# A change to a kernel

A Trainium2 kernel in raw Bass. Each change is traced through the code before it is run; then its result is given, and at the end why.

## The inputs

From the reference program:

~~~python
D_MODEL = 1024
BATCH = 1
SEQ = 1024
DEPTH = 1
DEC_BATCH = 8
DEC_SEQ = 1
PAST_LEN = 2048
PAGE_SIZE = 128
NSA_HEADS = 8
NSA_KV_HEADS = 2
NSA_GROUP = NSA_HEADS // NSA_KV_HEADS
HEAD_DIM = 64
ROPE_DIM = HEAD_DIM // 4
ROPE_THETA = 500000.0
CMP_BLOCK = 32
CMP_STRIDE = 16
SEL_BLOCK = 64
SEL_TOPN = 16
WINDOW = 512
Q_BLOCK = 128
FORCE_BONUS = 1000.0
N_NSA_ROWS = 4
DN_HEADS = 4
DN_HEAD_DIM = 128
DN_WIDTH = DN_HEADS * DN_HEAD_DIM
DN_CONV = 4
DN_CHUNK = 64
N_GROUPS = 4
EXPERTS_PER_GROUP = 8
N_EXPERTS = N_GROUPS * EXPERTS_PER_GROUP
TOP_K = 2
D_EXPERT = 512
MOE_BLOCK = 128
EPS = 1e-6
NSA_Q_COLS = NSA_HEADS * HEAD_DIM
NSA_KV_COLS = NSA_KV_HEADS * HEAD_DIM
SPLIT_SIZES = (NSA_Q_COLS,) + (NSA_KV_COLS,) * 6 + (NSA_HEADS * 3, 3 * DN_WIDTH, DN_HEADS, DN_HEADS, DN_WIDTH, D_MODEL, D_MODEL)
IN_COLS = sum(SPLIT_SIZES)
kernel_name = 'hybrid_nsa_gdn_hmoe_step'
~~~

The reference program's inputs, by name, type and shape:

~~~text
x_prompt: float32 [1, 1024, 1024]
x_sample: float32 [8, 1, 1024]
cache_nsa: float32 [1, 160, 128, 4, 2, 64]
page_table: int32 [8, 16]
state_win: float32 [1, 8, 512, 2, 2, 64]
state_dn_conv: float32 [1, 8, 3, 1536]
state_dn_S: float32 [1, 8, 4, 128, 128]
norm_mix: float32 [1, 1024]
w_in: float32 [1, 1024, 5408]
q_norm: float32 [1, 64]
k_norm: float32 [1, 3, 64]
cmp_pos: float32 [1, 2, 32, 64]
w_cmp: float32 [1, 2, 32, 64, 64]
dn_conv_w: float32 [1, 4, 1536]
dn_A_log: float32 [1, 4]
dn_dt_bias: float32 [1, 4]
dn_norm: float32 [1, 128]
w_proj_a: float32 [1, 512, 1024]
w_proj_b: float32 [1, 512, 1024]
w_out: float32 [1, 1024, 1024]
norm_ffn: float32 [1, 1024]
w_router_g: float32 [1, 1024, 4]
b_router_g: float32 [1, 4]
w_router_e: float32 [1, 1024, 32]
b_router_e: float32 [1, 32]
w_gate: float32 [1, 32, 1024, 512]
w_up: float32 [1, 32, 1024, 512]
w_down: float32 [1, 32, 512, 1024]
~~~

## The kernel

This version passes the check below. Parts that the changes do not touch are left out, as marked.

~~~python
from contextlib import ExitStack
import numpy as np
import concourse.bass as bass
from concourse import mybir
F32 = mybir.dt.float32
I32 = mybir.dt.int32
ALU = mybir.AluOpType
ACT = mybir.ActivationFunctionType
AX = mybir.AxisListType
P = 128
D = 1024
KD = D // P
TP = 1024
TS = 8
TT = TP + TS
NT = TP // P
PAST = 2048
# ... lines 18 to 20 left out
NH, NKV, HD = 8, 2, 64
ROT = 8
DH, DD = 4, 128
DW = DH * DD
NE, NG, EPG = 32, 4, 8
# ... lines 26 to 35 left out
QKV0, AB0, Z0, MA0, MB0 = 1304, 2840, 2848, 3360, 4384
RAB, RZ, RW = 1304, 1312, 1824
def constants():
    cols, where, at = [], {}, 0
# ... lines 40 to 89 left out
    def at(self, name, offset, shape, dt=F32):
        self.n += 1
        return self.nc.alloc_sbuf_tensor_at(f"{name}_{self.n}", shape, dt, offset=offset)
# ... lines 93 to 96 left out
        def sem(name):
            self.made.append(self.nc.alloc_semaphore(prefix + name))
            return self.made[-1]
# ... lines 100 to 104 left out
class Region:
    def __init__(self, L, start, end):
        self.L, self.start, self.end = L, start, end
    def __call__(self, name, shape, dt=F32):
        size = int(np.prod(shape[1:])) * (2 if dt == mybir.dt.bfloat16 else 4)
        r = self.L.at(name, self.start, shape, dt)
        self.start += (size + 31) // 32 * 32
        assert self.start <= self.end, (name, self.start, self.end)
        return r
BASE = 16512
A_HT = BASE
A_CONST = A_HT + KD * TT * 4
A_OB = A_CONST + ((CONST.shape[1] * 4 + 31) // 32) * 32
A_R = A_OB + DH * TT * 4
A_RS = A_R + NT * RW * 4
A_DN = A_RS + RW * 4
A_OA = A_DN + 12 * TT * 4
A_FREE = A_OA + DH * TT * 4
# ... lines 123 to 127 left out
A_W = A_R + (NT + 1) * D * 4
A_SMALL = A_END - 4096
A_OS = A_SMALL - 2048
def block_norm(nc, L, PS, C, x_p, x_s, gain, hT):
    ctx = ExitStack()
    with ctx:
        sem = L.signals.named("")
        x_loaded = [sem(f"n_x_loaded{i}") for i in range(3)]
        gain_loaded, squares_done, rs_ready, xn_ready, tp_done, ht_done, dve_step = map(
            sem, ("n_gain_loaded", "n_squares_done", "n_rs_ready", "n_xn_ready", "n_tp_done", "n_ht_done", "n_dve_step"))
        x = L.at("x", A_R, [P, 3, D])
        junk = L.at("junk", A_R + 12288, [P, D])
        xn = L.at("xn", A_R + 16384, [P, 2, D])
        ss = L.at("ss", A_R + 24576, [P, 16])
        rs = L.at("rs", A_R + 24576 + 64, [P, 16])
        g = L.at("gain", A_R + 24576 + 128, [P, KD])
        rows = [P] * NT + [TS]
# ... lines 145 to 199 left out
        self.engine, self.semaphore, self.n = engine, semaphore, 0
# ... lines 201 to 204 left out
def block_project(nc, L, PS, C, w_in, hT, R, Rs, dnT, state_conv, conv_w, A_log, dt_bias, q_norm, k_norm, state_win, ab_p, ab_s,
                  out_conv_p, out_conv_s, kv_p, kv_s, win_p, win_s):
    NC = 12
    NR = 4 + 3 * TS
    ctx = ExitStack()
    with ctx:
        sem = L.signals.named("p_")
        w_loaded = [sem(f"w_loaded{i}") for i in range(2)]
        mm_done, act_copied = sem("mm"), sem("act_copied")
        rows_loaded, rows_tp, tail_tp, tail_copied, conv_done, silu_done, sq_done, sum_done, sum_copied, root_done, bcast_done, unit_done = map(
            sem, ("rows_loaded", "rows_tp", "tail_tp", "tail_copied", "conv", "silu", "sq", "sum", "sum_copied", "root", "bcast", "unit"))
        par_loaded, gain_loaded, act_step, dve_step, qsq_done, qss_done, mean_done, r_done, gain_ready, x_done, xg_done, rope_done, stored = map(
            sem, ("par_loaded", "gain_loaded", "act_step", "dve_step", "qsq", "qss", "mean", "r", "gain", "x", "xg", "rope", "stored"))
        w = [L.at("w0", A_OB, [P, KD, 512]), L.at("w1", A_OA, [P, KD, 512])]
        wv = w_in.rearrange("(k p) n -> p k n", p=P)
        F = Region(L, A_FREE, A_END - 512)
        acc = F("conv_acc", [P, 2, TT])
        rows = L.at("conv_rows", A_FREE, [NR, NC * P])
# ... lines 223 to 226 left out
        ss, mean, r = (F("q_" + n, [P, NT + 1, 12]) for n in ("ss", "mean", "r"))
        par, y, z = F("decay_par", [P, 8]), F("decay_y", [P, NT, 4]), F("decay_z", [P, NT, 4])
        taps = F("conv_taps", [P, NC, NR])
        sq = F("q_sq", [P, 2, 12, HD])
# ... lines 231 to 235 left out
        for c, (pieces, at) in enumerate(loads):
# ... lines 237 to 255 left out
        Z = 6
# ... lines 257 to 304 left out
                    ins = nc.tensor.transpose(PS[4][:, c * NR:(c + 1) * NR], rows[0:NR, c * P:(c + 1) * P], C["ident"][0:NR, 0:NR])
# ... lines 306 to 311 left out
                    ins = nc.tensor.transpose(PS[7][0:3 + TS, x * P:(x + 1) * P], dnT[:, 4 * j + x, TP - 3:TT], C["ident"])
# ... lines 313 to 329 left out
                        ins = nc.tensor.matmul(out[:, t * P:(t + 1) * P], rn[:, k:k + 1].to_broadcast([P, P]), C["ident"], start=True, stop=True)
                else:
                    ins = nc.tensor.matmul(out[:, 0:TS], rn[0:TS, 64 + c:65 + c].to_broadcast([TS, P]), C["ident"][0:TS, 0:TS], start=True, stop=True)
# ... lines 333 to 503 left out
def block_delta(nc, L, PS, C, dnT, ab, S_out):
    ctx = ExitStack()
    with ctx:
        sem = L.signals.named("g_")
# ... lines 508 to 510 left out
        first_tp, wT_done, wT_copied, vnew_done, vnew_copied, o_done, qs_scaled, s_done, s_ready = map(
# ... lines 512 to 517 left out
        B = [t("B0", H4), t("B1", H4)]
# ... lines 519 to 537 left out
        def _(pe):
# ... lines 539 to 545 left out
            def rows(c):
                if c >= 2:
                    pe.wait_ge(vnew_copied, c - 1)
                    pe.wait_ge(qs_scaled, c - 1)
                for h in heads:
                    nc.tensor.transpose(PS[0][:, hs[h]], dnT[:, 4 + h, tok(c)], C["ident"])
                for h in heads:
                    ins = nc.tensor.transpose(PS[1][:, hs[h]], dnT[:, 8 + h, tok(c)], C["ident"])
                ins.then_inc(rows_tp, 1)
# ... lines 555 to 567 left out
                    ins = nc.tensor.transpose(PS[3][:, hs[h]], Bf[:, h, :], C["ident"])
# ... lines 569 to 656 left out
                    ins = nc.gpsimd.tensor_tensor(TU[c % 2][:, half, 0], bc2(C["ident"]), Bf[:, 2 * half:2 * half + 2, :], ALU.subtract)
# ... lines 658 to 701 left out
                    ins = nc.vector.scalar_tensor_tensor(TU[i][:, half, 1], v4(PS[3])[:, 2 * half:2 * half + 2, :], -1.0, bc2(C["ident"]), ALU.mult, ALU.add)
# ... lines 703 to 737 left out
        def _(act):
            def exps(c, d):
# ... lines 740 to 745 left out
                Dm, bias, scale = ((D1, gcol[i], -1.0), (D2, ngcol[i], 1.0))[d]
# ... lines 747 to 782 left out
def block_delta_sample(nc, L, PS, C, state_S, dnT, ab_s, Os, S_out):
    ctx = ExitStack()
    with ctx:
        sem = L.signals.named("e_")
        S_loaded = sem("S_loaded")
        S_stored = [sem("S_stored0"), sem("S_stored1")]
        diag_done, row_done, row_ready, kS_done, v_ready, vdiag_done, vb_done, T1_done, S_ready, o_done, o_copied, otp_done, dve_step = map(
# ... lines 790 to 816 left out
                nc.gpsimd.tensor_tensor(rdiag[:, i], C["ident"][0:TS, 0:TS].unsqueeze(1).to_broadcast([TS, DH, TS]),
                                        ab_s[0:TS, 0, 4 * i:4 * i + 4].unsqueeze(2).to_broadcast([TS, DH, TS]), ALU.mult).then_inc(diag_done, 1)
# ... lines 819 to 822 left out
                nc.gpsimd.tensor_tensor(diag[:, b % 2], C["ident"].unsqueeze(1).to_broadcast([P, DH, P]),
                                        vn[:, :, b].unsqueeze(2).to_broadcast([P, DH, P]), ALU.mult).then_inc(vdiag_done, 1)
# ... lines 825 to 848 left out
                ins = nc.tensor.transpose(PS[4][0:TS, h * P:(h + 1) * P], oT[:, h, :], C["ident"])
# ... lines 850 to 879 left out
def block_gate_compress(nc, L, PS, C, dnT, Os, R, Rs, dn_norm, obT, gates_p, gates_s, qT, kT, cmp_pos, w_cmp, cpos, kv_cmp):
    ctx = ExitStack()
    with ctx:
        sem = L.signals.named("h_")
        gain_loaded, silu_done, zg_done, sq_done, ss_done, mean_done, r_done, y_done, y_tp_done, ob_copied, dve_step = map(
            sem, ("gain", "silu", "zg", "sq", "ss", "mean", "r", "y", "y_tp", "ob_copied", "dve_step"))
        qk_tp_done, q_copied, k_copied = map(sem, ("qk_tp", "q_copied", "k_copied"))
        pos_loaded, pos_tp, pos_copied, w_loaded, half_done, x_copied, kv_done, c_done, c_copied, twin_ready = map(
            sem, ("pos_loaded", "pos_tp", "pos_copied", "w_loaded", "half", "x_copied", "kv", "c", "c_copied", "twin"))
        Wg = L.at("h_wg", A_OA, [P, 2, 16, 2, 64])
        T = Region(L, A_FREE, A_OS)
        sq, y, gain = T("h_sq", [P, 2, DH, P]), T("h_y", [P, 2, DH, P]), T("h_gain", [P, P])
        ss, mean, r = (T("h_" + s, [P, NT + 1, DH]) for s in ("ss", "mean", "r"))
# ... lines 893 to 938 left out
            nc.vector.tensor_tensor(twin[:, :], C["ident"][:, 0:64], C["ident"][:, 64:P], ALU.add).then_inc(twin_ready, 1)
# ... lines 940 to 971 left out
        def _(pe):
# ... lines 973 to 976 left out
                    ins = nc.tensor.transpose(PS[2 * (c % 2)][:, j * P:j * P + n], x[:, j * P:(j + 1) * P], C["ident"][0:n, 0:n])
# ... lines 978 to 981 left out
                    ins = nc.tensor.transpose(PS[2 * (c % 2) + 1][:, j * P:j * P + n], x[:, at:at + P], C["ident"][0:n, 0:n])
                ins.then_inc(qk_tp_done, 1)
            pe.wait_ge(pos_loaded, 32)
            nc.tensor.transpose(PS[6][:, 0:32], pos[:, :], C["ident"][0:32, 0:32]).then_inc(pos_tp, 1)
            pe.wait_ge(w_loaded, 128)
            pe.wait_ge(k_copied, NT + 1)
            for i in range(2):
                for l in range(16):
                    for g in range(2):
                        rows = slice(64 * g, 64 * g + 64)
# ... lines 992 to 995 left out
            for i in range(2):
                for l in range(16):
                    for a in range(2):
                        rows = slice(64 * a, 64 * a + 64)
# ... lines 1000 to 1010 left out
                    ins = nc.tensor.transpose(PS[c % 2][:, h * P:h * P + n], y[0:n, c % 2, h, :], C["ident"][0:n, 0:n])
# ... lines 1012 to 1028 left out
def block_cmp_norm(nc, L, PS, C, k_gain, n, B, kc, kcT, base, end, bank=0):
    ctx = ExitStack()
    with ctx:
        sem = L.signals.named(f"r{B}_")
        loaded, mean_done, r_done, k_ready, tp_done, copied, dve_step = map(sem, ("loaded", "mean", "r", "k_ready", "tp", "copied", "dve_step"))
        T = Region(L, base, end)
        gain = T("r_gain", [P, HD])
        sq = T("r_sq", [P, 2 * B, HD])
        mean, r = T("r_mean", [P, 2 * B]), T("r_r", [P, 2 * B])
# ... lines 1038 to 1075 left out
                nc.tensor.transpose(PS[bank + s % 2][:, 0:n], kc[:, s, :], C["ident"][0:n, 0:n]).then_inc(tp_done, 1)
def block_attend_prompt(nc, L, PS, C, qT, kT, kcT, kv_cmp, R, gates, oaT):
# ... lines 1078 to 1080 left out
    with ctx:
        sem = L.signals.named("a_")
        s_done, max_done, exp_done, sc_ready, tp_done, act_pt, dve_pt, pv_done, fin_done, o_done, dve_step, pool_step = map(
            sem, ("s", "max", "exp", "sc", "tp", "act_pt", "dve_pt", "pv", "fin", "o", "dve_step", "pool_step"))
        T = Region(L, A_MID - 2 * TT * 4, A_OA)
# ... lines 1086 to 1111 left out
        def at(i, branch, k):
            return (CMP, SEL + k * P, WINB + (k - window(i)) * P)[branch]
# ... lines 1114 to 1137 left out
        def _(pe):
            def score(u, k):
# ... lines 1140 to 1142 left out
                for piece in seg[k]:
# ... lines 1144 to 1146 left out
                    for part in piece:
# ... lines 1148 to 1157 left out
                        for g in range(2):
                            rows = slice(64 * g, 64 * g + 64)
# ... lines 1160 to 1163 left out
                                ins = nc.tensor.matmul(s[:, g, c:c + cols], C["ident"], mask, start=False, stop=(m == len(masks) - 1))
                    ins.then_inc(s_done, 1)
                    n += 1
            def turn(f):
# ... lines 1168 to 1181 left out
                        ins = nc.tensor.transpose(bank[0:keys, x * P:(x + 1) * P], Pb[u % 2][:, g, at:at + keys], C["ident"])
                ins.then_inc(tp_done, 1)
# ... lines 1184 to 1211 left out
        def copy_quad(engine, f):
            u, k, n, quad = stream[f]
            engine.wait_ge(tp_done, f + 1)
# ... lines 1215 to 1230 left out
        def _(dve):
# ... lines 1232 to 1250 left out
            def scales(u):
                i, j = units[u]
                dve.wait_ge(exp_done, piece_base[u + 1])
                if u >= 2:
                    dve.wait_ge(tp_done, last_of_unit[u - 2] + 1)
# ... lines 1256 to 1264 left out
            def finish(u):
# ... lines 1266 to 1268 left out
                if u >= 2:
                    dve.wait_ge(o_done, u - 1)
# ... lines 1271 to 1286 left out
        def _(pool):
            for u, (i, j) in enumerate(units):
# ... lines 1289 to 1292 left out
                nc.gpsimd.tensor_tensor(o, o, t[:, 2 * P:3 * P], ALU.add).then_inc(o_done, 1)
        @block.scalar
        def _(act):
            def exps(u, k):
# ... lines 1297 to 1299 left out
                if u >= 2:
                    act.wait_ge(tp_done, last_of_unit[u - 2] + 1)
                    act.wait_ge(sc_ready, u - 1)
                seen = 0
                for piece in seg[k]:
# ... lines 1305 to 1308 left out
                    for part in piece:
                        branch, a, k0, tiles, col = part
                        c0, c, w, o = stat(branch, 0), stat(branch, a), width(part), at(i, branch, k0)
                        for g in range(2):
                            ins = nc.scalar.activation(Pb[u % 2][:, g, o:o + w], S[n % 2][:, g, col:col + w], ACT.Exp,
                                                       bias=nmax[:, u % 2, c0 + g:c0 + g + 1], accum_out=total[:, u % 2, c + g:c + g + 1])
# ... lines 1315 to 1325 left out
def block_window_keys(nc, L, PS, C, state_win, page_table, qT, kT, gates_s, qbd, snew, g64, pages, sw):
    ctx = ExitStack()
    with ctx:
        sem = L.signals.named("w_")
        zeroed, qbd_ready, loaded, other_loaded, tp_done, act_copied, dve_copied, s_done, new_done = map(
            sem, ("zeroed", "qbd", "loaded", "other_loaded", "tp", "act_copied", "dve_copied", "s", "new"))
# ... lines 1332 to 1335 left out
        def _(sp):
            for b in range(TS):
                sp.dma_start(kw[:, b], state_win[b, :, 0:P].rearrange("(t p) c -> p t c", p=P)).then_inc(loaded, 16)
            sp.dma_start(pages[:, :], page_table.rearrange("(a b) n -> a (b n)", a=1)).then_inc(other_loaded, 16)
            sp.dma_start(g64[:, :], gates_s[:, :].rearrange("b (h i) -> b h i", i=3)).then_inc(other_loaded, 16)
            sp.wait_ge(other_loaded, 32)
        @block.gpsimd
        def _(pool):
            nc.gpsimd.memset(qbd[:, :, :], 0.0).then_inc(zeroed, 1)
            pool.wait_ge(zeroed, 1)
# ... lines 1346 to 1350 left out
        def _(pe):
            pe.wait_ge(loaded, 16 * TS)
            for b in range(TS):
# ... lines 1354 to 1356 left out
                    ins = nc.tensor.transpose(PS[b % 4][:, t * P:(t + 1) * P], kw[:, b, t, :], C["ident"])
                ins.then_inc(tp_done, 1)
# ... lines 1359 to 1366 left out
        def _(act):
            for b in range(0, TS, 2):
                act.wait_ge(tp_done, b + 1)
                nc.scalar.copy(kwT[:, b, :], PS[b % 4]).then_inc(act_copied, 1)
        @block.vector
        def _(dve):
            for b in range(1, TS, 2):
                dve.wait_ge(tp_done, b + 1)
                nc.vector.tensor_copy(kwT[:, b, :], PS[b % 4]).then_inc(dve_copied, 1)
            dve.wait_ge(s_done, 1)
            nc.vector.tensor_copy(snew[:, :], PS[5][0:64, 0:2]).then_inc(new_done, 1)
# ... lines 1378 to 1380 left out
def block_cache_keys(nc, L, PS, C, cache, pages, w_cmp, cpos, qbd, kcs, vcs):
    HP = NPAGE // 2
    ctx = ExitStack()
    with ctx:
        sem = L.signals.named("k_")
        loaded = [sem(f"loaded{i}") for i in range(3)]
        twin_ready, w_loaded, tp_done, act_copied, dve_copied, half_done, x_act, x_dve, s_done, kv_done, c_copied = map(
            sem, ("twin", "w_loaded", "tp", "act_copied", "dve_copied", "half", "x_act", "x_dve", "s", "kv", "c_copied"))
        X_ = Region(L, A_R, A_RS)
        W = X_("k_w", [P, 2, 8, 2, 64])
# ... lines 1391 to 1393 left out
        Y = Region(L, A_DN + 36864, A_OA - 2080)
        X = Y("k_X", [P, 4, P])
# ... lines 1396 to 1399 left out
        def copies(engine, parity, done):
            def copy(b, n):
                half, q = n // 6, n % 6
                engine.wait_ge(tp_done, QS * b + n + 1)
                src = PS[4 + n % 2]
                put = nc.scalar.copy if parity == 0 else nc.vector.tensor_copy
                at = 1024 * half + 512 * (q % 2)
                if b >= 2:
                    engine.wait_ge(half_done if q < 4 else s_done, b - 1)
                if q < 4:
                    s = src.rearrange("p (h q t) -> p t q h", q=8, t=2)
                    for g in range(2):
                        for t in range(2):
                            ins = put(T2[b % 2][64 * t:64 * t + 64, q // 2, g, :, at // 16:at // 16 + 32], s[64 * g:64 * g + 64, t])
                else:
                    ins = put(T3[b % 2][:, at:at + 512], src)
                ins.then_inc(done, 1)
            def halves(b):
# ... lines 1418 to 1421 left out
                if parity == 0:
                    nc.scalar.copy(X[64:P, :, 0:NCS], v[64:P, :, 1:NCS + 1]).then_inc(x_act, 1)
                else:
                    nc.vector.tensor_copy(X[0:64, :, 0:NCS], v[0:64, :, 0:NCS]).then_inc(x_dve, 1)
            def sums(b):
                engine.wait_ge(kv_done, b + 1)
                nc.vector.tensor_tensor(kcs[0:NCS, b, :], PS[7][0:NCS, 0:P], cpos[0:NCS, 0, :], ALU.add).then_inc(c_copied, 1)
                nc.vector.tensor_tensor(vcs[0:NCS, b, :], PS[7][0:NCS, P:2 * P], cpos[0:NCS, 1, :], ALU.add).then_inc(c_copied, 1)
# ... lines 1430 to 1442 left out
        def _(sp):
            for s, (b, half) in enumerate(steps):
                if s >= 3:
                    sp.wait_ge(tp_done, 6 * (s - 2))
                for p in range(HP):
                    page = sp.value_load(pages[0:1, NPAGE * b + HP * half + p:NPAGE * b + HP * half + p + 1], min_val=0, max_val=cache.shape[0] - 1)
                    sp.dma_start(stage[s % 3][:, p], cache[bass.ds(page, 1), :, 0:3 * P].rearrange("a t (i c) -> (a t) i c", c=P)).then_inc(loaded[s % 3], 16)
        @block.tensor
        def _(pe):
            def turn(b, n):
# ... lines 1453 to 1460 left out
                    ins = nc.tensor.transpose(PS[4 + n % 2][:, k * P:(k + 1) * P], stage[s % 3][:, 4 * (q % 2) + k, q // 2, :], C["ident"])
                ins.then_inc(tp_done, 1)
            def compress(b, c):
                i, g = c // 2, c % 2
                if c == 0:
                    pe.wait_ge(act_copied, QS // 2 * (b + 1))
                    pe.wait_ge(dve_copied, QS // 2 * (b + 1))
                    if b == 0:
                        pe.wait_ge(w_loaded, 128)
# ... lines 1470 to 1477 left out
            def scores(b, c):
                ins = nc.tensor.matmul(PS[c][0:64, :], qbd[:, b, :], T3[b % 2][:, 512 * c:512 * c + 512], start=(b == 0), stop=(b == TS - 1))
# ... lines 1480 to 1496 left out
                        if n < 4:
                            compress(b - 1, n)
                        elif n < 8:
                            scores(b - 1, n - 4)
                        elif n == 8:
                            join(b - 1)
        @block.vector
# ... lines 1504 to 1510 stand in the diff
        v_loaded, pool_v_loaded, act_v_loaded, vw_loaded = map(sem, ("v_loaded", "pool_v_loaded", "act_v_loaded", "vw_loaded"))
        c_done, grouped, g_copied, imp_done, ct_done, ct_copied, pd_done, pd_copied, pt_done, act_pt, dve_pt, o_done = map(
            sem, ("c", "grouped", "g_copied", "imp", "ct", "ct_copied", "pd", "pd_copied", "pt", "act_pt", "dve_pt", "o"))
        max_done, exp_done, p_ready, pg_ready, dve_step, pd_ready, o_copied, otp_done = map(
            sem, ("max", "exp", "p_ready", "pg_ready", "dve_step", "pd_ready", "o_copied", "otp"))
        X = Region(L, A_R, A_RS)
        v_lo = X("b_vlo", [P, 4, NPAGE, P])
        ss = X("b_ss", [64, PAST + 1])
# ... lines 1519 to 1523 left out
        v_hi = L.at("b_vhi", A_DN, [P, 4, NPAGE, P])
        vw_lo = L.at("b_vwlo", A_DN + 32768, [P, TS - 1, WIN // P, P])
# ... lines 1526 to 1529 left out
        def load_values(queue, first, end, loaded):
            for n in range(first, end):
                b, p = n // NPAGE, n % NPAGE
                v = v_lo[:, b] if b < 4 else v_hi[:, b - 4]
                page = queue.value_load(pages[0:1, n:n + 1], min_val=0, max_val=cache.shape[0] - 1)
                queue.dma_start(v[:, p, :], cache[bass.ds(page, 1), :, 3 * P:4 * P].rearrange("a t c -> (a t) c")).then_inc(loaded, 16)
        SP_END, POOL_END, ACT_MID, ACT_END = 46, 93, 101, TS * NPAGE
        @block.sync
        def _(sp):
            load_values(sp, 0, SP_END, v_loaded)
# ... lines 1540 to 1545 stand in the diff
        @block.tensor
        def _(pe):
            for b in range(TS):
                ins = nc.tensor.matmul(PS[6][0:64, 0:NCS], qbd[:, b, :], kcsT[:, b, 0:NCS], start=(b == 0), stop=(b == TS - 1))
            ins.then_inc(c_done, 1)
            pe.wait_ge(p_ready, 1)
            nc.tensor.matmul(PS[5][0:NCS, 0:64], pc[:, 0:NCS], C["group"][0:64, :], start=True, stop=True).then_inc(grouped, 1)
            pe.wait_ge(pg_ready, 1)
            nc.tensor.transpose(PS[7][0:NCS, 0:64], pcg[:, 0:NCS], C["ident"][0:64, 0:64]).then_inc(ct_done, 1)
# ... lines 1555 to 1557 left out
            for h in range(2):
                for t in range(8):
                    k = 8 * h + t
                    ins = nc.tensor.transpose(PS[4 + h][:, t * 64:(t + 1) * 64], ss[:, k * P:(k + 1) * P], C["ident"][0:64, 0:64])
                ins.then_inc(pt_done, 1)
            for t in range(NW):
                ins = nc.tensor.transpose(PS[0][:, t * 64:(t + 1) * 64], sw[:, t * P:(t + 1) * P], C["ident"][0:64, 0:64])
# ... lines 1565 to 1574 left out
            for half in range(2):
# ... lines 1576 to 1591 left out
                ins.then_inc(o_done, 1)
            pe.wait_ge(o_copied, 2)
            for b in range(TS):
                ins = nc.tensor.transpose(PS[3][:, 8 * b:8 * b + 8], osb[:, b, :], C["ident"][0:NH, 0:NH])
            ins.then_inc(otp_done, 1)
        @block.scalar
        def _(act):
            act.wait_ge(max_done, 1)
            nc.scalar.activation(pc[:, 0:NCS], PS[6][0:64, 0:NCS], ACT.Exp, bias=st[:, 0:1], accum_out=st[:, 1:2]).then_inc(exp_done, 1)
            act.wait_ge(grouped, 1)
            nc.scalar.copy(pgT[0:NCS, :], PS[5][0:NCS, 0:64]).then_inc(g_copied, 1)
            act.wait_ge(ct_done, 1)
            nc.scalar.copy(pcT[0:NCS, :], PS[7][0:NCS, 0:64]).then_inc(ct_copied, 1)
            act.wait_ge(max_done, 2)
            nc.scalar.activation(sw[:, 1:WIN + 1], sw[:, 1:WIN + 1], ACT.Exp, bias=st[:, 4:5], accum_out=st[:, 6:7]).then_inc(exp_done, 1)
            load_values(act, POOL_END, ACT_MID, act_v_loaded)
            act.wait_ge(max_done, 3)
            nc.scalar.activation(ss[:, :], ss[:, :], ACT.Exp, bias=st[:, 3:4], accum_out=st[:, 5:6]).then_inc(exp_done, 1)
            act.wait_ge(pt_done, 1)
            nc.scalar.copy(PT[:, 0:8, :], PS[4][:, :].rearrange("p (t r) -> p t r", r=64)).then_inc(act_pt, 1)
            load_values(act, ACT_MID, ACT_END, act_v_loaded)
        @block.vector
        def _(dve):
# ... lines 1615 to 1617 left out
            nc.vector.tensor_reduce(st[:, 4:5], sw[:, 1:WIN + 1], AX.X, ALU.max, negate=True).then_inc(max_done, 1)
# ... lines 1619 to 1622 left out
            nc.vector.tensor_scalar(pcg[:, 0:NCS], pc[:, 0:NCS], g64[:, 0:1], None, ALU.mult).then_inc(pg_ready, 1)
# ... lines 1624 to 1630 left out
            nc.vector.tensor_tensor(ss[:, 0:PAST].rearrange("r (s k) -> r s k", k=64), PS[8][0:64, 0:PAST].rearrange("r (s k) -> r s k", k=64),
                                    msk[:, 0:NSEL - 1].unsqueeze(2).to_broadcast([64, NSEL - 1, 64]), ALU.add)
            step(nc.vector.tensor_tensor(ss[:, PAST:PAST + 1], snew[:, 0:1], msk[:, NSEL - 1:NSEL], ALU.add))
            nc.vector.tensor_reduce(st[:, 3:4], ss[:, :], AX.X, ALU.max, negate=True).then_inc(max_done, 1)
            dve.wait_ge(exp_done, 3)
            step(nc.vector.reciprocal(st[:, 8:10], st[:, 5:7]))
            step(nc.vector.tensor_tensor(st[:, 10:12], st[:, 8:10], g64[:, 1:3], ALU.mult))
            nc.vector.memset(sw[:, 0:1], 0.0)
            step(nc.vector.tensor_scalar(ss[:, :], ss[:, :], st[:, 10:11], None, ALU.mult))
            step(nc.vector.tensor_scalar(sw[:, 1:WIN + 1], sw[:, 1:WIN + 1], st[:, 11:12], None, ALU.mult))
            nc.vector.tensor_scalar(pdd[:, 0, :], C["ident"][0:64, 0:64], ss[:, PAST:PAST + 1], None, ALU.mult).then_inc(pd_ready, 1)
            nc.vector.tensor_scalar(pdd[:, 1, :], C["ident"][0:64, 0:64], sw[:, WIN:WIN + 1], None, ALU.mult).then_inc(pd_ready, 1)
# ... lines 1643 to 1647 left out
            nc.vector.tensor_copy(pd[:, :, :], PS[6][0:TS, 0:P].rearrange("b (i r) -> b i r", r=64)).then_inc(pd_copied, 1)
            for i in range(2):
                dve.wait_ge(o_done, i + 1)
                for q in range(4):
                    ins = nc.vector.tensor_copy(osb[:, 4 * i + q, :], PS[1 + i][32 * q:32 * q + NH, 0:P])
                ins.then_inc(o_copied, 1)
            dve.wait_ge(otp_done, 1)
# ... lines 1655 to 1685 stand in the diff
                q, c = m // 2, 128 * (m % 2)
                if m % 2 == 0 and t0 == 0:
                    pe.wait_ge(g_loaded[q % 3], 32 * (q // 3 + 1))
                b = 4 * (u % 2)
                if u >= 2:
                    pe.wait_ge(t_done, 2 * (u - 1))
                for i in range(2):
                    for k in range(KD):
                        ins = nc.tensor.matmul(PS[b + i][:, 0:n], wg[q % 3][:, k, i, c:c + P], hT[:, k, t0:t0 + n], start=(k == 0), stop=(k == KD - 1))
                if u == 0:
                    pe.wait_ge(wab_loaded, 48)
                for i, (w, o) in enumerate(((wa, oaT), (wb, obT))):
                    for k in range(4):
                        ins = nc.tensor.matmul(PS[b + 2 + i][:, 0:n], w[:, k, m * P:(m + 1) * P], o[:, k, t0:t0 + n], start=(k == 0), stop=(k == 3))
                ins.then_inc(mm_done, 1)
        @block.scalar
        def _(act):
            for u, (m, t0, n) in enumerate(units):
                act.wait_ge(mm_done, u + 1)
# ... lines 1705 to 1709 left out
        def _(dve):
            for u, (m, t0, n) in enumerate(units):
                for i in range(2):
                    dve.wait_ge(sig_done, 2 * u + i + 1)
                    nc.vector.tensor_tensor(sg[u % 2][:, i, 0:n], sg[u % 2][:, i, 0:n], PS[4 * (u % 2) + 2 + i][:, 0:n], ALU.mult).then_inc(t_done, 1)
        @block.gpsimd
        def _(pool):
# ... lines 1717 to 1742 stand in the diff
            n = tiles[t][1]
            sp.wait_ge(h2_done, t + 1)
            sp.dma_start(h2_rows[t * P:t * P + n, :], h2[0:n, t % 2, :]).then_inc(h2_stored[t % 2], 16)
        @block.sync
        def _(sp):
            for t, n in tiles:
                if t >= 2:
                    sp.wait_ge(x1_done, t - 1)
# ... lines 1751 to 1758 stand in the diff
                    sp.dma_start(bias[:, NG:NG + NE], b_re.unsqueeze(0).to_broadcast([P, NE])).then_inc(small_loaded, 16)
                if t >= 1:
                    store(sp, t - 1)
            store(sp, NT)
            sp.wait_ge(h2_stored[0], 16 * 5)
            sp.wait_ge(h2_stored[1], 16 * 4)
            sp.wait_ge(zeroed, 1)
            sp.dma_start(h2_rows[TT:TT + 1, :], zrow[:, :]).then_inc(zero_stored, 16)
            sp.wait_ge(zero_stored, 16)
        @block.tensor
        def _(pe):
            def project(t, n):
                if t >= 2:
# ... lines 1772 to 1797 stand in the diff
            nc.vector.memset(zrow[:, :], 0.0).then_inc(zeroed, 1)
            nc.vector.memset(logits[:, NT, :], 0.0).then_inc(zeroed, 1)
# ... lines 1800 to 1819 stand in the diff
        @block.scalar
        def _(act):
            for t, n in tiles:
# ... lines 1823 to 1840 stand in the diff
                pool.wait_ge(mean_done, t + 1)
                nc.gpsimd.tensor_tensor(r[0:n, t:t + 1], mean[0:n, t:t + 1], C["mhalf"][0:n, 0:1], ALU.pow).then_inc(r_done, 1)
                pool.wait_ge(xn_done, t + 1)
                nc.gpsimd.tensor_tensor(h2[0:n, t % 2, :], h2[0:n, t % 2, :], gain[0:n, :], ALU.mult).then_inc(h2_done, 1)
def expert_weights(L, w_gate, w_up, w_down):
    sem = L.signals.named("f_")
    gu_loaded, d_loaded = ([sem(n + str(i)) for i in range(2)] for n in ("gu_loaded", "d_loaded"))
    W = [L.at(f"f_W{i}", A_W + 49152 * i, [P, 3 * 4096]) for i in range(2)]
    wg, wu = ([w[:, o:o + 4096].rearrange("p (k n) -> p k n", k=KD) for w in W] for o in (0, 4096))
    wd = [w[:, 8192:12288].rearrange("p (k n) -> p k n", k=4) for w in W]
    source = lambda w, e: w.rearrange("e (k p) n -> e p k n", p=P)[bass.ds(e, 1)].rearrange("a p k n -> (a p) k n")
    def load_gate_and_up(queue, par, e):
        for dst, w in ((wg[par], w_gate), (wu[par], w_up)):
            queue.dma_start(dst, source(w, e)).then_inc(gu_loaded[par], 16)
    def load_down(queue, par, e):
        queue.dma_start(wd[par], source(w_down, e)).then_inc(d_loaded[par], 16)
    return wg, wu, wd, gu_loaded, d_loaded, load_gate_and_up, load_down
def block_route(nc, L, PS, C, logits, weight, tokens, slot_weight, blocks, weights):
# ... lines 1859 to 1861 left out
    with ctx:
        sem = L.signals.named("t_")
        step_sem, exp_in, exp_done, a_ready, rank_done, iota_done, iota_ready, hot_ready, table_done = map(
            sem, ("step", "exp_in", "exp", "a_ready", "rank", "iota", "iota_ready", "hot_ready", "table"))
        load_gate_and_up, load_down = weights[5:]
        Y = Region(L, A_HT, A_CONST)
# ... lines 1868 to 1875 left out
        before = Y("t_before", [P, NT1 + 1, NE])
# ... lines 1877 to 1883 left out
        Z = Region(L, A_W + 49152, A_OA)
# ... lines 1885 to 1889 left out
        def _(dve):
# ... lines 1891 to 1905 left out
            V.tensor_tensor(ga[:, :, :], g, b3(mx[:, :, :], NG), ALU.subtract).then_inc(exp_in, 1)
# ... lines 1907 to 1978 left out
        def _(act):
            act.wait_ge(iota_done, 1)
            nc.scalar.copy(iota[:, :], PS[2][:, 0:P]).then_inc(iota_ready, 1)
# ... lines 1982 to 1999 left out
def block_experts(nc, L, PS, C, weights, h2_rows, tokens, slot_weight, blocks, y_p, y_s):
    ctx = ExitStack()
    with ctx:
        sem = L.signals.named("f_")
        counts_opened = sem("counts_opened")
        wg, wu, wd, gu_loaded, d_loaded, load_gate_and_up, load_down = weights
# ... lines 2006 to 2009 left out
        T = Region(L, A_HT, A_CONST)
# ... lines 2011 to 2065 left out
        def _(pool):
# ... lines 2067 to 2073 left out
            def gather_next(par, u, u_next, b):
                pool.wait_ge(tp_done[1 - par], u_next)
# ... lines 2076 to 2098 left out
        def _(pe):
            def transpose_rows(par, u):
                pe.wait_ge(x_loaded[par], 16 * u)
                for k in range(KD):
                    ins = nc.tensor.transpose(PS[k // 4][:, (k % 4) * P:(k % 4 + 1) * P], x[par][:, k * P:(k + 1) * P], C["ident"])
                ins.then_inc(tp_done[par], 1)
# ... lines 2105 to 2125 left out
                    ins = nc.tensor.transpose(PS[4][:, k * P:(k + 1) * P], a[:, k * P:(k + 1) * P], C["ident"])
# ... lines 2127 to 2130 left out
        def _(act):
            def copy_rows(par, u):
                act.wait_ge(tp_done[par], u + 1)
                nc.scalar.copy(xT[par][:, 0:4, :], PS[0][:, :].rearrange("p (k n) -> p k n", k=4)).then_inc(xT_act[par], 1)
# ... lines 2135 to 2146 left out
        def _(dve):
            def copy_rows(par, u):
                dve.wait_ge(tp_done[par], u + 1)
# ... lines 2150 to 2164 left out
def load_constants(nc, L, table):
    t = L.at("constants", A_CONST, [P, CONST.shape[1]])
    with nc.semaphore("constants_loaded") as loaded, nc.Block() as block:
# ... lines 2168 to 2172 left out
def build(nc, I, O):
    L = Layout(nc)
    whole = nc.alloc_psum_tensor("psum", [P, 4096], F32)
    PS = [whole[:, 512 * i:512 * i + 512] for i in range(8)] + [whole[:, :]]
    C = load_constants(nc, L, I["shape_constants"])
    hT = L.at("hT", A_HT, [P, KD, TT])
    R = L.at("R", A_R, [P, NT, RW])
    Rs = L.at("Rs", A_RS, [TS, RW])
    block_norm(nc, L, PS, C, I["x_prompt"], I["x_sample"], I["norm_mix"][0], hT)
    dnT = L.at("dnT", A_DN, [P, 12, TT])
    ab_p = L.at("ab_p", A_END - 512, [P, NT, 8])
    ab_s = L.at("ab_s", A_END - 256, [TS, 1, 8])
    rows = lambda ap: ap.rearrange("b t i g d -> b t (i g d)")
    block_project(nc, L, PS, C, I["w_in"][0], hT, R, Rs, dnT, I["state_dn_conv"][0], I["dn_conv_w"][0], I["dn_A_log"][0], I["dn_dt_bias"][0],
                  I["q_norm"][0], I["k_norm"][0], rows(I["state_win"][0]), ab_p, ab_s, O["conv_prompt"][0, 0], O["conv_sample"][0],
                  rows(O["kv_prompt"][0])[0], rows(O["kv_sample"][0])[:, 0], rows(O["win_prompt"][0])[0], rows(O["win_sample"][0]))
    obT = L.at("obT", A_OB, [P, DH, TT])
    Os = L.at("Os", A_OS, [TS, DW])
    block_delta(nc, L, PS, C, dnT, ab_p, O["S_prompt"][0, 0])
    block_delta_sample(nc, L, PS, C, I["state_dn_S"][0], dnT, ab_s, Os, O["S_sample"][0])
    L.signals.renew()
    S = Region(L, A_SMALL, A_END)
# ... lines 2195 to 2197 left out
    oaT = L.at("oaT", A_OA, [P, 4, TT])
    block_gate_compress(nc, L, PS, C, dnT, Os, R, Rs, I["dn_norm"][0], obT, gates_p, gates_s, qT, kT, I["cmp_pos"][0], I["w_cmp"][0], cpos, kv_cmp)
    block_cmp_norm(nc, L, PS, C, I["k_norm"][0, 2], NCP, 1, kv_cmp[0:NCP, 0:1, :], kcT, A_FREE, A_SMALL)
    block_attend_prompt(nc, L, PS, C, qT, kT, kcT, kv_cmp, R, gates_p, oaT)
    L.signals.renew()
    Z = Region(L, A_FREE, A_SMALL)
    kcs, vcs, kcsT, qbd = Z("kcs", [P, TS, P]), Z("vcs", [P, TS, P]), Z("kcsT", [P, TS, P]), Z("qbd", [P, TS, 64])
# ... lines 2205 to 2226 stand in the diff
_INS = ["x_prompt", "x_sample", "cache_nsa", "page_table", "state_win", "state_dn_conv", "state_dn_S",
        "norm_mix", "w_in", "q_norm", "k_norm", "cmp_pos", "w_cmp", "dn_conv_w", "dn_A_log", "dn_dt_bias", "dn_norm",
        "w_proj_a", "w_proj_b", "w_out", "norm_ffn", "w_router_g", "b_router_g", "w_router_e", "b_router_e",
        "w_gate", "w_up", "w_down"]
_OUTS = [("y_prompt", (1, TP, D)), ("y_sample", (TS, 1, D)), ("kv_prompt", (1, 1, TP, 4, NKV, HD)), ("kv_sample", (1, TS, 1, 4, NKV, HD)),
         ("win_prompt", (1, 1, WIN, 2, NKV, HD)), ("win_sample", (1, TS, WIN, 2, NKV, HD)),
         ("conv_prompt", (1, 1, 3, 3 * DW)), ("conv_sample", (1, TS, 3, 3 * DW)),
# ... lines 2234 to 2240 left out
    ins = {n: nc.dram_tensor(n, a.shape, mybir.dt.from_np(a.dtype), kind="ExternalInput").ap() for n, a in arrays.items()}
# ... lines 2242 to 2245 left out
~~~

## The check

Each version is built for the chip and then run in the instruction-level simulator with its race detector on. The run must end, and the outputs must be finite and agree with the reference within bounds. A version can fail by a data race, a semaphore race, a deadlock, NaN or inf, wrong values, a read of memory that it has not written, or a refusal by the build. The simulator fills memory that was never written with NaN and refuses most reads of bytes that still belong to an earlier tile. The race detector takes semaphore waits and drains, with what follows from them, as order. Queue order serves between TensorE's matmuls and transposes, except in the row-tile case below; on another engine it does not order a compute instruction's write after an earlier compute instruction's read, whatever the distance. It also counts as data races, when nothing orders them, two engines on one PSUM bank and 32-partition quadrant, reads included; two matmuls from different row tiles of one tiling mode into one bank and quadrant; and two Pool instructions in which different Q7 cores both read or both write the same 16 partitions, the cores being counted from each operand's start partition. A wait on an engine's compute instruction covers its earlier compute instructions. Most reads of SBUF or PSUM bytes last written under another tensor's name are refused, padding included.

## Change 1, to the kernel above

~~~diff
--- before.py
+++ after.py
@@ -1504,7 +1504,11 @@
         def _(dve):
             nc.vector.tensor_tensor(twin[:, :], C["ident"][:, 0:64], C["ident"][:, 64:P], ALU.add).then_inc(twin_ready, 1)
             copies(dve, 1, dve_copied)
-def block_attend_sample(nc, L, PS, C, cache, pages, state_win, kcsT, vcs, qbd, snew, g64, sw, Rs, oaT):
+def load_gate_weights(queue, w_in, q, wg, g_loaded):
+    wv = w_in.rearrange("(k p) n -> p k n", p=P)
+    for i, at in enumerate((MA0, MB0)):
+        queue.dma_start(wg[q % 3][:, :, i, :], wv[:, :, at + 256 * q:at + 256 * q + 256]).then_inc(g_loaded[q % 3], 16)
+def block_attend_sample(nc, L, PS, C, cache, pages, state_win, kcsT, vcs, qbd, snew, g64, sw, Rs, oaT, w_in, wg, g_loaded):
     ctx = ExitStack()
     with ctx:
         sem = L.signals.named("b_")
@@ -1540,6 +1544,8 @@
             for b in range(TS):
                 dst = vw_lo[:, b] if b < TS - 1 else vw_hi[:, 0]
                 sp.dma_start(dst, state_win[b, :, P:2 * P].rearrange("(t p) c -> p t c", p=P)).then_inc(vw_loaded, 16)
+            sp.wait_ge(o_done, 1)
+            load_gate_weights(sp, w_in, 0, wg, g_loaded)
         @block.gpsimd
         def _(pool):
             load_values(pool, SP_END, POOL_END, pool_v_loaded)
@@ -1655,31 +1661,29 @@
             o = PS[3][:, 0:64].rearrange("p (b h) -> p h b", h=NH)
             for g in range(2):
                 nc.vector.tensor_copy(oaT[64 * g:64 * g + 64, :, TP:TT], o[64 * g:64 * g + 64, 4 * g:4 * g + 4, :])
-def block_merge(nc, L, PS, C, w_in, w_a, w_b, hT, oaT, obT, mixed):
+def block_merge(nc, L, PS, C, w_in, w_a, w_b, w_out, hT, oaT, obT, mixed, wg, g_loaded, wo, wo_loaded):
     ctx = ExitStack()
     with ctx:
         sem = L.signals.named("x_")
         wab_loaded, mm_done, sig_done, t_done, m_done = map(sem, ("wab_loaded", "mm", "sig", "t", "m"))
-        g_loaded = [sem(f"g_loaded{i}") for i in range(3)]
-        wa = L.at("x_wa", A_R, [P, 4, D])
-        wb = L.at("x_wb", A_R + 16384, [P, 4, D])
+        wa = L.at("x_wa", A_DN, [P, 4, D])
+        wb = L.at("x_wb", A_DN + 16384, [P, 4, D])
         T = Region(L, A_R + 32768, A_R + 41856)
         sg = [T(f"x_sig{i}", [P, 2, 512]) for i in range(2)]
-        wg = [L.at(f"x_wg{i}", A_DN + 16384 * i, [P, KD, 2, 256]) for i in range(3)]
-        wv = w_in.rearrange("(k p) n -> p k n", p=P)
         units = [(m, t0, n) for m in range(KD) for t0, n in THIRDS]
         block = ctx.enter_context(nc.Block())
         @block.sync
         def _(sp):
             for g in range(2):
                 sp.dma_start(wa[64 * g:64 * g + 64, :, :], w_a[256 * g:256 * g + 256].rearrange("(j d) n -> d j n", d=HD)).then_inc(wab_loaded, 16)
-            for q in range(4):
-                if q == 1:
-                    sp.dma_start(wb[:, :, :], w_b.rearrange("(j p) n -> p j n", p=P)).then_inc(wab_loaded, 16)
+            sp.dma_start(wb[:, :, :], w_b.rearrange("(j p) n -> p j n", p=P)).then_inc(wab_loaded, 16)
+            for q in range(1, 4):
                 if q >= 3:
                     sp.wait_ge(mm_done, 6 * (q - 2))
-                for i, at in enumerate((MA0, MB0)):
-                    sp.dma_start(wg[q % 3][:, :, i, :], wv[:, :, at + 256 * q:at + 256 * q + 256]).then_inc(g_loaded[q % 3], 16)
+                load_gate_weights(sp, w_in, q, wg, g_loaded)
+            for i in range(2):
+                sp.wait_ge(mm_done, 6 * (i + 2))
+                sp.dma_start(wo[i][:, :, :], w_out[512 * i:512 * i + 512].rearrange("(k p) n -> p k n", p=P)).then_inc(wo_loaded, 16)
         @block.tensor
         def _(pe):
             for u, (m, t0, n) in enumerate(units):
@@ -1717,26 +1721,28 @@
             for u, (m, t0, n) in enumerate(units):
                 pool.wait_ge(t_done, 2 * u + 2)
                 nc.gpsimd.tensor_tensor(mixed[m][:, t0:t0 + n], sg[u % 2][:, 0, 0:n], sg[u % 2][:, 1, 0:n], ALU.add).then_inc(m_done, 1)
-def block_out(nc, L, PS, C, x_p, x_s, w_out, norm_ffn, w_rg, w_re, b_rg, b_re, mixed, x1, h2_rows, logits, y_p, y_s):
+def block_out(nc, L, PS, C, x_p, x_s, norm_ffn, w_rg, w_re, b_rg, b_re, mixed, wo, wo_loaded, h2_rows, logits, y_p, y_s):
     ctx = ExitStack()
     with ctx:
         sem = L.signals.named("o_")
-        w_loaded, small_loaded, zeroed, zero_stored, mm_done, x1_done, sq_done, mean_done, r_done, xn_done, h2_done, tp_done, h2T_done, lg_done, lg_copied, bias_done = map(
-            sem, ("w_loaded", "small", "zeroed", "zero_stored", "mm", "x1", "sq", "mean", "r", "xn", "h2", "tp", "h2T", "lg", "lg_copied", "bias"))
+        small_loaded, scaled, zeroed, zero_stored, mm_done, x1_done, sq_done, mean_done, r_done, xn_done, h2_done, tp_done, x1T_done, lg_done, lg_copied, summed = map(
+            sem, ("small", "scaled", "zeroed", "zero_stored", "mm", "x1", "sq", "mean", "r", "xn", "h2", "tp", "x1T", "lg", "lg_copied", "summed"))
         x_loaded = [sem("x_loaded0"), sem("x_loaded1")]
         h2_stored = [sem("h2_stored0"), sem("h2_stored1")]
-        x1_stored = sem("x1_stored")
-        wo = L.at("o_w", A_HT, [P, KD, D])
-        Y = Region(L, A_DN, A_OA)
+        x1_stored = [sem(f"x1_stored{i}") for i in range(3)]
+        Y = Region(L, A_HT, A_CONST)
         x = Y("o_x", [P, 2, D])
         junk = Y("o_junk", [P, D])
         h2 = Y("o_h2", [P, 2, D])
-        h2T = Y("o_h2T", [P, 2, KD, P])
+        x1T = Y("o_x1T", [P, 2, KD, P])
         gain = Y("o_gain", [P, D])
-        wr = Y("o_wr", [P, KD, NG + NE])
-        bias = Y("o_bias", [P, NG + NE])
-        zrow = Y("o_zero", [1, D])
-        ss, mean, r = Y("o_ss", [P, 16]), Y("o_mean", [P, 16]), Y("o_r", [P, 16])
+        Z = Region(L, A_DN, A_DN + 32768)
+        x1 = Z("o_x1", [P, 3, D])
+        wr = Z("o_wr", [P, KD, NG + NE])
+        gk = Z("o_gk", [P, KD])
+        bias = Z("o_bias", [P, NG + NE])
+        zrow = Z("o_zero", [1, D])
+        ss, mean, r = Z("o_ss", [P, 16]), Z("o_mean", [P, 16]), Z("o_r", [P, 16])
         tiles = [(t, P) for t in range(NT)] + [(NT, TS)]
         block = ctx.enter_context(nc.Block())
         def store(sp, t):
@@ -1751,8 +1757,8 @@
                 src = x_p[0, t * P:(t + 1) * P, :] if t < NT else x_s[:, 0, :]
                 sp.dma_start(x[0:n, t % 2, :], src).then_inc(x_loaded[t % 2], 16)
                 if t == 0:
-                    sp.dma_start(wo[:, :, :], w_out.rearrange("(k p) n -> p k n", p=P)).then_inc(w_loaded, 16)
                     sp.dma_start(gain[:, :], norm_ffn.unsqueeze(0).to_broadcast([P, D])).then_inc(small_loaded, 16)
+                    sp.dma_start(gk[:, :], norm_ffn.rearrange("(k p) -> p k", p=P), allow_slow_non_contiguous=True).then_inc(small_loaded, 16)
                     sp.dma_start(wr[:, :, 0:NG], w_rg.rearrange("(k p) n -> p k n", p=P)).then_inc(small_loaded, 16)
                     sp.dma_start(wr[:, :, NG:NG + NE], w_re.rearrange("(k p) n -> p k n", p=P)).then_inc(small_loaded, 16)
                     sp.dma_start(bias[:, 0:NG], b_rg.unsqueeze(0).to_broadcast([P, NG])).then_inc(small_loaded, 16)
@@ -1772,26 +1778,27 @@
                     pe.wait_ge(x1_done, t - 1)
                 for half in range(2):
                     for k in range(KD):
-                        ins = nc.tensor.matmul(PS[2 * (t % 2) + half][0:n, :], mixed[k][:, t * P:t * P + n], wo[:, k, 512 * half:512 * half + 512], start=(k == 0), stop=(k == KD - 1))
+                        if t == 0 and half == 0 and k % 4 == 0:
+                            pe.wait_ge(wo_loaded, 16 * (k // 4 + 1))
+                        ins = nc.tensor.matmul(PS[2 * (t % 2) + half][0:n, :], mixed[k][:, t * P:t * P + n], wo[k // 4][:, k % 4, 512 * half:512 * half + 512], start=(k == 0), stop=(k == KD - 1))
                 ins.then_inc(mm_done, 1)
-            pe.wait_ge(w_loaded, 16)
             project(0, P)
             for t, n in tiles:
                 if t + 1 < len(tiles):
                     project(*tiles[t + 1])
-                pe.wait_ge(h2_done, t + 1)
+                pe.wait_ge(x1_done, t + 1)
                 if t >= 1:
-                    pe.wait_ge(h2T_done, t)
+                    pe.wait_ge(x1T_done, t)
                 for k in range(KD):
-                    ins = nc.tensor.transpose(PS[4 + k // 4][:, (k % 4) * P:(k % 4) * P + n], h2[0:n, t % 2, k * P:(k + 1) * P], C["ident"][0:n, 0:n])
+                    ins = nc.tensor.transpose(PS[4 + k // 4][:, (k % 4) * P:(k % 4) * P + n], x1[0:n, t % 3, k * P:(k + 1) * P], C["ident"][0:n, 0:n])
                 ins.then_inc(tp_done, 1)
-                pe.wait_ge(h2T_done, t + 1)
+                pe.wait_ge(x1T_done, t + 1)
                 if t == 0:
-                    pe.wait_ge(small_loaded, 80)
+                    pe.wait_ge(scaled, 1)
                 if t >= 2:
                     pe.wait_ge(lg_copied, t - 1)
                 for k in range(KD):
-                    ins = nc.tensor.matmul(PS[6 + t % 2][0:n, 0:NG + NE], h2T[:, t % 2, k, 0:n], wr[:, k, :], start=(k == 0), stop=(k == KD - 1))
+                    ins = nc.tensor.matmul(PS[6 + t % 2][0:n, 0:NG + NE], x1T[:, t % 2, k, 0:n], wr[:, k, :], start=(k == 0), stop=(k == KD - 1))
                 ins.then_inc(lg_done, 1)
         @block.vector
         def _(dve):
@@ -1800,20 +1807,24 @@
             dve.wait_ge(zeroed, 2)
             def copy_logits(t, n):
                 dve.wait_ge(lg_done, t + 1)
-                nc.vector.tensor_tensor(logits[0:n, t, :], PS[6 + t % 2][0:n, 0:NG + NE], bias[0:n, :], ALU.add).then_inc(lg_copied, 1)
-            dve.wait_ge(small_loaded, 80)
+                nc.vector.scalar_tensor_tensor(logits[0:n, t, :], PS[6 + t % 2][0:n, 0:NG + NE], r[0:n, t:t + 1], bias[0:n, :], ALU.mult, ALU.add).then_inc(lg_copied, 1)
+            dve.wait_ge(small_loaded, 96)
+            nc.vector.tensor_tensor(wr[:, :, :], wr[:, :, :], gk[:, :].unsqueeze(2).to_broadcast([P, KD, NG + NE]), ALU.mult).then_inc(scaled, 1)
             for t, n in tiles:
                 dve.wait_ge(mm_done, t + 1)
                 dve.wait_ge(x_loaded[t % 2], 16 * (t // 2 + 1))
+                if t >= 3:
+                    dve.wait_ge(sq_done, t - 2)
+                    dve.wait_ge(tp_done, t - 2)
+                    dve.wait_ge(x1_stored[t % 3], 16 * (t // 3))
                 for half in range(2):
                     s = slice(512 * half, 512 * half + 512)
-                    ins = nc.vector.tensor_tensor(x1[0:n, t, s], PS[2 * (t % 2) + half][0:n, :], x[0:n, t % 2, s], ALU.add)
+                    ins = nc.vector.tensor_tensor(x1[0:n, t % 3, s], PS[2 * (t % 2) + half][0:n, :], x[0:n, t % 2, s], ALU.add)
                 ins.then_inc(x1_done, 1)
                 dve.wait_ge(r_done, t + 1)
                 if t >= 2:
                     dve.wait_ge(h2_stored[t % 2], 16 * (t // 2))
-                    dve.wait_ge(tp_done, t - 1)
-                nc.vector.tensor_scalar(h2[0:n, t % 2, :], x1[0:n, t, :], r[0:n, t:t + 1], None, ALU.mult).then_inc(xn_done, 1)
+                nc.vector.tensor_scalar(h2[0:n, t % 2, :], x1[0:n, t % 3, :], r[0:n, t:t + 1], None, ALU.mult).then_inc(xn_done, 1)
                 if t >= 1:
                     copy_logits(*tiles[t - 1])
             copy_logits(*tiles[NT])
@@ -1823,18 +1834,19 @@
                 act.wait_ge(x1_done, t + 1)
                 if t >= 1:
                     act.wait_ge(sq_done, t)
-                nc.scalar.activation(junk[0:n, :], x1[0:n, t, :], ACT.Square, accum_out=ss[0:n, t:t + 1]).then_inc(sq_done, 1)
-                act.dma_start(y_p[t * P:(t + 1) * P, :] if t < NT else y_s, x1[0:n, t, :]).then_inc(x1_stored, 16)
+                nc.scalar.activation(junk[0:n, :], x1[0:n, t % 3, :], ACT.Square, accum_out=ss[0:n, t:t + 1]).then_inc(sq_done, 1)
+                act.dma_start(y_p[t * P:(t + 1) * P, :] if t < NT else y_s, x1[0:n, t % 3, :]).then_inc(x1_stored[t % 3], 16)
                 act.wait_ge(tp_done, t + 1)
                 if t >= 2:
                     act.wait_ge(lg_done, t - 1)
                 for half in range(2):
-                    ins = nc.scalar.copy(h2T[:, t % 2, 4 * half:4 * half + 4, 0:n], PS[4 + half][:, :].rearrange("p (k n) -> p k n", k=4)[:, :, 0:n])
-                ins.then_inc(h2T_done, 1)
-            act.wait_ge(x1_stored, 16 * (NT + 1))
+                    ins = nc.scalar.copy(x1T[:, t % 2, 4 * half:4 * half + 4, 0:n], PS[4 + half][:, :].rearrange("p (k n) -> p k n", k=4)[:, :, 0:n])
+                ins.then_inc(x1T_done, 1)
+            for s in x1_stored:
+                act.wait_ge(s, 16 * 3)
         @block.gpsimd
         def _(pool):
-            pool.wait_ge(small_loaded, 80)
+            pool.wait_ge(small_loaded, 96)
             for t, n in tiles:
                 pool.wait_ge(sq_done, t + 1)
                 nc.gpsimd.tensor_scalar(mean[0:n, t:t + 1], ss[0:n, t:t + 1], 1.0 / D, EPS, ALU.mult, ALU.add).then_inc(mean_done, 1)
@@ -2205,22 +2217,25 @@
     snew, g64 = Z("snew", [64, 2]), Z("g64", [64, 3])
     pages = Z("pages", [1, TS * NPAGE], I32)
     sw = L.at("sw", A_OA - 2080, [64, WIN + 1])
+    wg = [L.at(f"x_wg{i}", at, [P, KD, 2, 256]) for i, at in enumerate((A_R, A_R + 16384, A_DN + 32768))]
+    wo = [L.at(f"o_w{i}", at, [P, 4, D]) for i, at in enumerate((A_R + 16384, A_DN + 32768))]
+    g_loaded = [nc.alloc_semaphore(f"g_loaded{i}") for i in range(3)]
+    wo_loaded = nc.alloc_semaphore("wo_loaded")
     block_window_keys(nc, L, PS, C, rows(I["state_win"][0]), I["page_table"], qT, kT, gates_s, qbd, snew, g64, pages, sw)
     cache = I["cache_nsa"][0].rearrange("n t i g d -> n t (i g d)")
     block_cache_keys(nc, L, PS, C, cache, pages, I["w_cmp"][0], cpos, qbd, kcs, vcs)
     block_cmp_norm(nc, L, PS, C, I["k_norm"][0, 2], NCS, TS, kcs[0:NCS, :, :], kcsT, A_R, A_RS, 4)
-    block_attend_sample(nc, L, PS, C, cache, pages, rows(I["state_win"][0]), kcsT, vcs, qbd, snew, g64, sw, Rs, oaT)
+    block_attend_sample(nc, L, PS, C, cache, pages, rows(I["state_win"][0]), kcsT, vcs, qbd, snew, g64, sw, Rs, oaT, I["w_in"][0], wg, g_loaded)
     L.signals.renew()
     lo, hi = L.at("mixed_lo", A_R + 41856, [P, 4, TT]), L.at("mixed_hi", A_FREE, [P, 4, TT])
     mixed = [(lo, hi)[m // 4][:, m % 4, :] for m in range(KD)]
-    block_merge(nc, L, PS, C, I["w_in"][0], I["w_proj_a"][0], I["w_proj_b"][0], hT, oaT, obT, mixed)
+    block_merge(nc, L, PS, C, I["w_in"][0], I["w_proj_a"][0], I["w_proj_b"][0], I["w_out"][0], hT, oaT, obT, mixed, wg, g_loaded, wo, wo_loaded)
     K = Region(L, A_OB, A_R)
     logits, tokens, weight, blocks = K("logits", [P, NT + 1, NG + NE]), K("tokens", [P, MAXBLK + 2, 2], I32), K("weight", [P, NT + 1, 2]), K("blocks", [1, 64], I32)
     slot_weight = K("slot_weight", [P, MAXBLK])
-    x1 = L.at("x1", A_R, [P, NT + 1, D])
     h2_rows = nc.dram_tensor("h2_rows", [TT + 1, D], F32, kind="Internal").ap()
-    block_out(nc, L, PS, C, I["x_prompt"], I["x_sample"], I["w_out"][0], I["norm_ffn"][0], I["w_router_g"][0], I["w_router_e"][0],
-              I["b_router_g"][0], I["b_router_e"][0], mixed, x1, h2_rows, logits, O["y_prompt"][0], O["y_sample"][:, 0])
+    block_out(nc, L, PS, C, I["x_prompt"], I["x_sample"], I["norm_ffn"][0], I["w_router_g"][0], I["w_router_e"][0],
+              I["b_router_g"][0], I["b_router_e"][0], mixed, wo, wo_loaded, h2_rows, logits, O["y_prompt"][0], O["y_sample"][:, 0])
     weights = expert_weights(L, I["w_gate"][0], I["w_up"][0], I["w_down"][0])
     block_route(nc, L, PS, C, logits, weight, tokens, slot_weight, blocks, weights)
     block_experts(nc, L, PS, C, weights, h2_rows, tokens, slot_weight, blocks, O["y_prompt"][0], O["y_sample"][:, 0])
~~~

### Trace

1. Hunks in order.
- `load_gate_weights` is a new helper: two DMAs into `wg[q % 3]`, each adding 16 to `g_loaded[q % 3]`.
- `block_attend_sample`: SP waits `o_done` 1, then loads `wg[0]`.
- `block_merge`: `wa`/`wb` move to `A_DN`, `wb` is loaded at once, the q loop starts at 1, and two `wo` loads are added on `wo_loaded`.
- `block_out`: `wo` arrives in two halves; `x1` becomes three slots; logits are projected from raw `x1`, with the gain folded into `wr` and `r` applied afterwards; `x1_stored` becomes three semaphores; `small_loaded` goes from 80 to 96.
- `build`: `wg`, `wo`, `g_loaded` and `wo_loaded` are allocated outside the blocks.

2. Addresses. `A_RS` = `A_R` + 8·1824·4 = `A_R` + 58368, and `A_DN` = `A_R` + 65664. `A_OA` = `A_DN` + 49536. `wg` slots of 16384 bytes lie at `A_R`, `A_R`+16384 and `A_DN`+32768 (ending at 49152). `wo` halves of 4·1024·4 = 16384 bytes share the second and third of those. `wa`/`wb` fill `A_DN` to +32768, `sg` takes `A_R`+32768 to +40960, and `mixed_lo` starts at +41856. Only the intended `wg`/`wo` pairs overlap within the merge.

3. Does the early `wg[0]` load hit live values? `v_lo` starts at `A_R` and takes 4·16·128·4 = 32768 bytes, so `wg[0]` covers batches 0 and 1. SP waits `o_done` 1, which the first `half` raises; DVE then copies batches 0 to 3 out of `PS[1]`. The matmul lines 1576 to 1591 are left out. Taking the first half as batches 0 to 3, as `osb[:, 4 * i + q, :]` shows, PE's reads of `v_lo` are over. Its loads had landed before those reads. `ss` lies above 32768. No conflict is visible.

4. Counts on `g_loaded`. PE waits `32 * (q // 3 + 1)`. Slot 0: two DMAs make 32 for q = 0; q = 3 is issued only after `mm_done` 6, which follows PE's first wait, then reaches 64. Slots 1 and 2 reach 32 once. Every wait needs the full count of what may have been issued. The semaphores are not made through `L.signals`, so the printed code gives `renew` no handle on them; the body of `renew` is left out.

5. Is the wait for `wg[1]` reuse right? There are 24 units, six per q. `wo[0]` waits `mm_done` 6·2 = 12, after q = 1; `wo[1]` waits 18, after q = 2. TensorE completes matmuls in order, so those slots are no longer read. The loading of the slots precedes PE's waits. Data order is sound here. `wab_loaded` gets 2 + 1 DMAs = 48, which matches.

6. `wo_loaded` across the blocks. SP runs
`sp.wait_ge(mm_done, 6 * (i + 2))`
`sp.dma_start(wo[i][:, :, :], ...).then_inc(wo_loaded, 16)`
for i = 0 and 1. Nothing waits for the first DMA between them: 12 to 18 on `mm_done` paces only the issue. PE then runs, at t = 0 and half = 0, `pe.wait_ge(wo_loaded, 16 * (k // 4 + 1))`: 16 at k = 0 and 32 at k = 4. Can 16 be reached without `wo[0]` having landed? Each DMA's 16 is the sum of engine completions. The Trainium skill's DMA page says two DMAs in flight on one semaphore can fill the count before the first has landed, and that DMAs on one queue are not ordered in completion.

7. Does something between the blocks order the two? The block end may gather the engines, but a block that needs its DMAs finished waits explicitly: `sp.wait_ge(other_loaded, 32)` and the closing waits on `x1_stored` show this. No printed line in the merge waits on `wo_loaded`, so both DMAs may be in flight when PE reaches the wait for 16. The wait for 32 is unambiguous; the wait for 16 can be met by increments of either. The k = 0 matmul reading `wo[0]` is then ordered after neither DMA in particular. This is a semaphore race on every schedule, whatever the actual timing, since no order is proved. Elsewhere partial counts are given one semaphore per slot, as with the new `x1_stored` triple.

8. Space in `block_out`. `Y`: 8192 + 4096 + 8192 + 8192 + 4096 = 32768 of 33024. `Z`: 12288 + 1152 + 32 + 160 + 4096 + 192 = 17920 of 32768. `wo[1]` at `A_DN`+32768 is outside it. The hT bytes are free after the merge.

9. Three-slot `x1`. At t = 3 DVE overwrites slot 0. ACT's read: `sq_done` 1. PE's: `tp_done` 1. The store: `x1_stored[0]` 16. DVE's own read by `tensor_scalar` needs more than queue order: at t = 2 DVE waited `h2_stored[0]` 16, whose store waits `h2_done` 1, after Pool's `xn_done` 1. So it is covered; in general iteration t−1 covers tile t−3. At t = 8 the values are 6, 6 and 32 on slot 2, and all can be reached. The final 48 on each slot matches three tiles.

10. `h2` no longer feeds PE, so dropping `tp_done` from its reuse leaves the store as last reader, waited through `h2_stored`. Deadlock: SP loads x[t] before store(t−1) and has issued store(t−2), which DVE needs at t. PE transposes tile t after `x1_done` t+1 with no need of h2. No cycle appears.

11. Arithmetic. Logits = r·Σ x1·(g·w) + bias, the same as before algebraically. `small_loaded`: gain, gk, two `wr`, two bias = 96. `wr` is scaled by DVE and PE waits `scaled` 1 before reading. `scalar_tensor_tensor` has one PSUM tensor input, and `r` was waited for by DVE through `r_done`.

12. Weighing. Space, slots, values and waits elsewhere hold on the printed lines. The wait for 16 on `wo_loaded` is the one fault: two unordered DMAs can both feed it. If it were not reported as such, the read of `wo[0]` would be the data race behind it. The forecast is a semaphore race at PE's first wait in `block_out`.

Verdict before the run: it fails with a semaphore race (chance of passing: 14 in 100).

### Result

The version failed with a semaphore race.

~~~text
SemaphoreRace: PE (I-16322) waits for semaphore $104 wo_loaded >= 16, which can be met by SP (I-15385) (incremented it to 16) and also by SP (I-15387) (incremented it to 32): on hardware the wait may pass after either.
~~~

## Trying a fix

Steps 6 and 7 found this: I-15385 and I-15387 are SP's two `wo` DMAs in `block_merge`, and I-16322 is PE's `wo_loaded >= 16` at `k = 0`. One semaphore per half tells the halves apart while PE can still start on `wo[0]`.

~~~diff
--- before.py
+++ after.py
@@ -1684,5 +1684,5 @@
             for i in range(2):
                 sp.wait_ge(mm_done, 6 * (i + 2))
-                sp.dma_start(wo[i][:, :, :], w_out[512 * i:512 * i + 512].rearrange("(k p) n -> p k n", p=P)).then_inc(wo_loaded, 16)
+                sp.dma_start(wo[i][:, :, :], w_out[512 * i:512 * i + 512].rearrange("(k p) n -> p k n", p=P)).then_inc(wo_loaded[i], 16)
         @block.tensor
         def _(pe):
@@ -1780,5 +1780,5 @@
                     for k in range(KD):
                         if t == 0 and half == 0 and k % 4 == 0:
-                            pe.wait_ge(wo_loaded, 16 * (k // 4 + 1))
+                            pe.wait_ge(wo_loaded[k // 4], 16)
                         ins = nc.tensor.matmul(PS[2 * (t % 2) + half][0:n, :], mixed[k][:, t * P:t * P + n], wo[k // 4][:, k % 4, 512 * half:512 * half + 512], start=(k == 0), stop=(k == KD - 1))
                 ins.then_inc(mm_done, 1)
@@ -2221,5 +2221,5 @@
     wo = [L.at(f"o_w{i}", at, [P, 4, D]) for i, at in enumerate((A_R + 16384, A_DN + 32768))]
     g_loaded = [nc.alloc_semaphore(f"g_loaded{i}") for i in range(3)]
-    wo_loaded = nc.alloc_semaphore("wo_loaded")
+    wo_loaded = [nc.alloc_semaphore(f"wo_loaded{i}") for i in range(2)]
     block_window_keys(nc, L, PS, C, rows(I["state_win"][0]), I["page_table"], qT, kT, gates_s, qbd, snew, g64, pages, sw)
     cache = I["cache_nsa"][0].rearrange("n t i g d -> n t (i g d)")
~~~

Each `wo_loaded[i]` gets one DMA's 16, so each PE wait counts that whole DMA and nothing else can meet it. `g_loaded`, `wab_loaded`, `small_loaded` and the `x1_stored` triple recount cleanly. The version needs one more semaphore, and the allocator's lines are left out, so a limit there is a small risk. A fault hidden behind the first message, in the reuse of slots or across the block boundary, is the larger one. Passing is likely. Chance of passing: 87 in 100.

The patched version passed the check.

The run confirms that a semaphore of its own for each `wo` half removes the race and that the added semaphore still fits the build; the patched version was not run on a chip. It is a cure: PE's first matmuls still need only `wo[0]`, and the second half is waited for at `k = 4`. No part of the change is given up, at the cost of one more semaphore. The printed lines show no other place with this slip.

## Why change 1 failed

The deciding rule is that a wait below the total of the DMAs that may be in flight on its semaphore does not show which of them has landed. It comes from the Trainium skill's DMA page, by which the semaphore counts engine completions. Before the change one load of `w_out` met one wait, `pe.wait_ge(w_loaded, 16)`.

A chip can be harmed: that page reports stale data measured on trn2 for two DMAs sharing a semaphore. Here PE could read a part of `wo[0]` not yet written (not run).

The trace in hindsight. Steps 6 and 7 decided it, and they hold. Step 3 rested on left-out lines: the batch grouping in PE's value matmuls, and that the value loads had landed before them. Step 4 left the body of `renew` open. The patched version's pass closes, for the simulator, the early `wg[0]` load, the three `x1` slots and the scaled router weights, none of which the patch touches.

To carry over. When several DMAs share a semaphore, check for each wait that every increment it does not count is ordered after the wait, or after the increments that it counts. A wait that only paces the issue of the second DMA, and does not wait for the first to land, gives neither order.
